# A change to a kernel

A Trainium2 kernel in raw Bass. Each change is traced through the code before it is run; then its result is given, and at the end why.

## The inputs

From the reference program:

~~~python
D_MODEL = 1024
BATCH = 1
SEQ = 256
DEPTH = 1
HEAD_DIM = 64
N_HEADS_MOBA = 8
N_HEADS_SB = 8
MOBA_WIDTH = N_HEADS_MOBA * HEAD_DIM
SB_WIDTH = N_HEADS_SB * HEAD_DIM
N_BRANCHES = 2
IN_WIDTH = 3 * MOBA_WIDTH + 3 * SB_WIDTH + N_BRANCHES * D_MODEL
MOBA_BLOCK = 256
MOBA_TOPK = 3
MOBA_Q_CHUNK = 16
SB_Q_BLOCK = 128
D_FF = 2816
CONV_WIDTH = 3
REL_BUCKETS = 32
REL_MAX_DIST = 128
NORM_EPS = 1e-6
NEG_INF = -1e30
DEPTH_2 = 2
GRID_W = 64
CTX_LEN = 256
EPS = 1e-6
A_WIDTH = D_MODEL // 2
A_CONV_W = 31
B_GROUPS = 4
B_WIDTH = D_MODEL // 2
B_GROUP_DIM = B_WIDTH // B_GROUPS
C_WIDTH = D_MODEL // 2
C_CONV_W = 3
N_Q_HEADS = (D_MODEL // 2) // HEAD_DIM
N_KV_HEADS = max(N_Q_HEADS // 4, 1)
Q_GROUP = N_Q_HEADS // N_KV_HEADS
ATT_WIDTH = N_Q_HEADS * HEAD_DIM
KV_WIDTH = N_KV_HEADS * HEAD_DIM
WINDOW = 128
BLOCK = 128
ROPE_BASE = 10000.0
NEG_INF_2 = -1e30
EVEN_IN = 3 * A_WIDTH + 2 * B_WIDTH
EVEN_MIX = A_WIDTH + B_WIDTH
ODD_MIX = C_WIDTH + ATT_WIDTH
def setup_inputs(seed=0):
    out = dict(first_inputs(seed))
    for name, value in second_inputs(seed + 1).items():
        if name != "x":
            out[name + "_2"] = value
    return out
def setup_inputs(seed=0):
    import zlib
    import numpy as np
    out = dict(_drawn_inputs(seed))
    spreads = {}
    factors = {'b_conv': 4.628,
     'ctx_2': 16.248,
     'c_ctx_2': 7.575,
     'e_norm_2': 8.0,
     'e_b_mod_2': 5.238,
     'e_a_conv_b_2': 8.0,
     'e_a_ln_g_2': 8.0,
     'e_a_ln_b_2': 8.0,
     'e_a_pw_b_2': 8.0,
     'o_norm_2': 7.673,
     'o_b_mod_2': 3.637,
     'o_sink_2': 8.0,
     'final_norm_2': 8.43}
    for name, (base, spread) in spreads.items():
        noise = np.random.default_rng([zlib.crc32(name.encode()), seed]).standard_normal(out[name].shape)
        drawn = base * np.exp(spread * noise) if base else spread * noise
        out[name] = __import__('jax').numpy.asarray(drawn.astype(out[name].dtype))
    for name, factor in factors.items():
        out[name] = (out[name] * factor).astype(out[name].dtype)
    return out
~~~

## The kernel

This version passes the check below. Parts that the changes do not touch are left out, as marked.

~~~python
import numpy as np
from contextlib import ExitStack
import concourse.bass as bass
from concourse import mybir
F32 = mybir.dt.float32
F32R = mybir.dt.float32r
BF16 = mybir.dt.bfloat16
ALU = mybir.AluOpType
ACT = mybir.ActivationFunctionType
AX_X = mybir.AxisListType.X
P = 128
T = 256
D = 1024
KT = D // P
# ... lines 15 to 19 left out
SPL = 3
# ... lines 21 to 24 left out
LIN_QKV, LIN_GATE, LIN_BR, LIN_OUT, LIN_FFN = 0, 12, 20, 24, 28
LIN_EIN = LIN_FFN + 3 * FF_STEPS
LIN_PW = LIN_EIN + 10
LIN_EOUT = LIN_PW + 1
LIN_OIN = LIN_EOUT + 4
LIN_OOUT = LIN_OIN + 13
N_LIN = LIN_OOUT + 4
W_PAIRS = 8
MOD_FIRST = 8
N_MOD = 48
LIN_OPEN = 1
ADA_SC_M, ADA_SH_M, ADA_GT_M, ADA_SH_F, ADA_SC_F, ADA_GT_F = 0, 4, 8, 12, 16, 20
E_SC, E_SH, E_GT, O_SC, O_SH, O_GT = 24, 28, 32, 36, 40, 44
# ... lines 38 to 44 left out
    order = [("lin", 0)] + [("mod", m) for m in range(MOD_FIRST)]
# ... lines 46 to 75 left out
VEC = {}
# ... lines 77 to 88 left out
def build(nc, xs_d, cond_d, vec_d, rel_d, w_d, fw_d, c0_d, c1_d, c2_d, c3_d, diff_d, out_d):
    ctx = ExitStack()
    with ctx:
# ... lines 92 to 94 left out
        def sem(name):
            if name not in sems:
                sems[name] = ctx.enter_context(nc.semaphore(name))
            return sems[name]
# ... lines 99 to 105 left out
        xs = sb("xs", [P, KT, 2 * T])
# ... lines 107 to 118 left out
        rstd = sb("rstd", [P, 2 * T])
        bank = [ctx.enter_context(nc.psum_tensor(f"bank{i}", [P, 512], F32)) for i in range(4)]
        wide = ctx.enter_context(nc.psum_tensor("wide", [P, 4, 512], F32))
# ... lines 122 to 126 left out
        norm_tmp = att[:, 0:2048].rearrange("p (k n) -> p k n", n=T)
        gain_sq = arena[:, 4096:6144].rearrange("p (k n) -> p k n", n=T)
# ... lines 129 to 136 left out
        mix = arena[:, 0:2048]
# ... lines 138 to 143 stand in the diff
        fw = consts[:, 1024:1536]
# ... lines 145 to 170 left out
        def col(name, i):
            return vec[:, bass.ds(VEC[name] + i, 1)]
        def modc(m, t, v=0):
            return modv[:, mod_col(m, t, v):mod_col(m, t, v) + 1]
        def shift_col(base, k, v=0):
            return modc(base + k // 2, k % 2, v)
        def conv_part(t, k, engine):
            acc, src = conv[:, t, :].rearrange("p (s n) -> p s n", s=2), u_pad[:, t, :, k:k + T]
            if t == 3:
                s = 0 if engine == "vector" else 1
                acc, src = acc[:, s, :], src[:, s, :]
            return acc, src
        def mod_row(base, v):
            return modv[:, 4 * base:4 * base + 16].rearrange("p (k v) -> p k v", v=2)[:, :, v]
        class Steps:
            def __init__(self, eng, name):
                self.eng, self.sem, self.base, self.off = eng, sem(name), 0, 0
            def mark(self, ins):
                self.base += 1
                ins.then_inc(self.sem, 1)
# ... lines 191 to 196 left out
            def leave(self, count):
# ... lines 198 to 211 stand in the diff
            def load(r, slot, freed=None):
                if freed is not None:
                    sp.wait_ge(sem("lo_done" if freed[0] == "lin" else "mod_done"), freed[1] + 1)
                src = w_d[bass.ds(r, 1), :, :].rearrange("a p n -> (a p) n")
                sp.dma_start(raw[:, slot, :], src).then_inc(sem(f"arrived{slot}"), 16)
            for r in range(MOD_FIRST + 4):
                load(r, r % RAW, ORDER[r - RAW] if r >= RAW else None)
            sp.wait_ge(sem("mod_done"), MOD_FIRST)
# ... lines 220 to 225 left out
            with sp.Fori(0, FF_STEPS - 1) as i:
                for n, (kind, first, step) in enumerate((("lin", LIN_FFN - 1, 3), ("lin", LIN_FFN, 3),
                                                         ("mod", E_SH, 1), ("lin", LIN_FFN + 1, 3))):
                    load(4 * i + r0 + 3 + n, (r0 + 3 + n) % RAW, (kind, step * i + first))
# ... lines 230 to 239 stand in the diff
            for h in range(NH):
                pool.wait_ge(sem("sb_ln"), h + 1)
                pool.wait_ge(sem("sb_relu"), h + 1)
                nc.gpsimd.tensor_tensor(sb_r, sb_r, sb_t, ALU.add).then_inc(sem("sb_sum"), 1)
                pool.wait_ge(sem("sb_sum"), h + 1)
                nc.gpsimd.tensor_tensor(sb_r, sb_r, past, ALU.mult).then_inc(sem("sb_kept"), 1)
            def product(c):
                pool.wait_ge(sem("gelu_done"), c + 1)
                pool.wait_ge(sem("value_conv"), c + 1)
                nc.gpsimd.tensor_tensor(cv, cv, cg, ALU.mult).then_inc(sem("ffn_mult"), 1)
# ... lines 250 to 274 left out
        def _(act):
# ... lines 276 to 279 left out
            act.dma_start(xs[:, :, 0:T], xs_d[:, :, 0:T]).then_inc(sem("x_loaded"), 16)
            act.dma_start(c0[:, :], c0_d).then_inc(sem("c0_loaded"), 16)
            act.dma_start(vec[:, :], vec_d).then_inc(sem("vec_loaded"), 16)
            def split(j, slot=None, rslot=None, arrived=None):
                if isinstance(j, int):
                    if j >= N_LIN:
                        return
                    r = RAW_OF_LIN[j]
                    slot, rslot, arrived = j % SPL, r % RAW, 16 * (r // RAW + 1)
                act.wait_ge(sem(f"arrived{rslot}"), arrived)
# ... lines 290 to 308 stand in the diff
                out = rstd[:, s * T:(s + 1) * T]
                me.mark(nc.scalar.activation(out, bank[2 + s][:, s * T:(s + 1) * T], ACT.Ln, bias=EPS_AP, scale=1.0 / D))
                me.wait()
                nc.scalar.activation(out, out, ACT.Exp, scale=-0.5).then_inc(sem("rstd_ready"), 1)
            def shift_hi(name):
                n, s, _, (sh, v), before = NORMS[name]
                for k in range(KT):
                    act.wait_ge(sem("normed"), before + k + 1)
                    nc.scalar.activation(h_hi[:, k, s * T:(s + 1) * T], norm_tmp[:, k, :], ACT.Identity,
                                         bias=shift_col(sh, k, v), scale=1.0).then_inc(sem("norm_hi"), 1)
# ... lines 319 to 331 left out
                              ).then_inc(sem(f"trev_loaded{h % TREV}"), 16)
# ... lines 333 to 339 stand in the diff
            split(1)
            with act.Fori(0, 2) as i:
                for n in range(6):
# ... lines 343 to 345 left out
                    act.wait_ge(sem("lin_done"), LIN_OPEN + j + 1)
# ... lines 347 to 350 left out
            act.dma_start(xs[:, :, T:2 * T], xs_d[:, :, T:2 * T]).then_inc(sem("ctx_loaded"), 16)
            for h in range(NH + 1):
                j = LIN_GATE + h
# ... lines 354 to 359 stand in the diff
                        load_trev(h + TREV)
                    if h:
                        act.wait_ge(sem("sb_sum"), h)
                    me.mark(nc.scalar.activation(sb_t, wide[:, 2, 0:384], ACT.Abs))
# ... lines 364 to 394 left out
                    act.wait_ge(sem("lin_done"), LIN_OPEN + j + 1)
# ... lines 396 to 406 left out
            act.dma_start(fw, fw_d).then_inc(sem("c2_loaded"), 16)
# ... lines 408 to 416 stand in the diff
                    nc.scalar.copy(h_hi[:, 4 * n:4 * n + 4, 0:T],
# ... lines 418 to 434 stand in the diff
            act.wait_ge(sem("gate_conv"), 1)
            nc.scalar.activation(cg, cg, ACT.Gelu_apprx_tanh).then_inc(sem("gelu_done"), 1)
            act.wait_ge(sem("ffn_mult"), 1)
            nc.scalar.copy(g_hi[:, :, :], cv).then_inc(sem("g_hi_done"), 1)
            j0, r0 = LIN_FFN + 2, RAW_OF_LIN[LIN_FFN + 2]
            with act.Fori(0, FF_STEPS - 1) as i:
                j = 3 * i + j0
                split(j + 2, (j0 + 2) % SPL, (r0 + 3) % RAW, 16 * i + 16 * ((r0 + 3) // RAW + 1))
                act.wait_ge(sem("lin_done"), LIN_OPEN + j + 1)
# ... lines 444 to 446 left out
                act.wait_ge(sem("lin_done"), LIN_OPEN + j + 2)
# ... lines 448 to 451 left out
                act.wait_ge(sem("ffn_mult"), i + 2)
# ... lines 453 to 464 stand in the diff
            act.wait_ge(sem("both_sums"), 1)
            me.mark(nc.scalar.activation(rstd2, rstd2, ACT.Ln, bias=eps2_col, scale=1.0 / D))
            me.wait()
            me.mark(nc.scalar.activation(rstd2, rstd2, ACT.Exp, scale=-0.5))
            nc.scalar.activation(rstd[:, 0:T], rstd[:, 0:T], ACT.Exp, scale=-0.5).then_inc(sem("rstd_ready"), 1)
# ... lines 470 to 487 left out
            for i in range(10):
# ... lines 489 to 505 left out
                act.wait_ge(sem("lin_done"), LIN_OPEN + LIN_EIN + i + 1)
                src = chunk_banks(i)
                if i < 4 and i % 2 == 0:
                    ins = nc.scalar.copy(u_pad[:, i:i + 2, :, 15:15 + T], src.rearrange("p t (s n) -> p t s n", s=2))
                elif i < 4:
                    if i == 3:
                        act.wait_ge(sem("glu_done"), 1)
                    ins = nc.scalar.activation(glu, src, ACT.Sigmoid)
                elif i < 6:
                    ins = nc.scalar.copy(b_val[:, 2 * (i - 4):2 * (i - 4) + 2, :], src)
                else:
                    t = 2 * (i - 6)
                    ins = nc.scalar.activation(sgate[:, t:t + 2, :], src, ACT.Silu)
                ins.then_inc(sem("ein_evac"), 1)
                if i >= 7:
                    fourier_out(i - 7)
# ... lines 522 to 528 stand in the diff
            act.wait_ge(sem("ln_sumsq"), 1)
            me.mark(nc.scalar.activation(rstd[:, :], bank[3][:, :], ACT.Ln, bias=EPS_AP, scale=1.0 / 512))
            me.wait()
            nc.scalar.activation(rstd[:, :], rstd[:, :], ACT.Exp, scale=-0.5).then_inc(sem("ln_rstd"), 1)
            preload(ACT.Silu)
            silu_at = []
            for t in range(5):
                if t < 4:
                    act.wait_ge(sem("ln_scaled"), t + 1)
                    me.mark(nc.scalar.activation(conv[:, t, :], conv[:, t, :], ACT.Silu, bias=col("ln_b", t),
                                                 scale=col("ln_g", t)))
# ... lines 540 to 547 left out
            act.wait_ge(sem("lin_done"), LIN_OPEN + LIN_PW + 1)
            for t in range(4):
                act.wait_ge(sem("y_b"), t + 1)
# ... lines 551 to 567 stand in the diff
                else:
# ... lines 569 to 575 left out
            def window_pt(p):
                for b in range(2):
                    act.wait_ge(sem("wt_done"), 2 * p + b + 1)
                    if p >= 2:
                        act.wait_ge(sem("wpv_done"), p - 1)
                    nc.scalar.copy(w_pt[p % 2][b], bank[2 + b][:, :]).then_inc(sem("wpt_ready"), 1)
            def oin_evac(c):
                act.wait_ge(sem("lin_done"), LIN_OPEN + LIN_OIN + 3 + c + 1)
                src = wide[:, c % 2, :].rearrange("p (t n) -> p t n", n=T)
                if c < 4:
                    ins = nc.scalar.copy(ccx[:, c:c + 2, 1:1 + T], src)
                elif c < 6:
                    ins = nc.scalar.copy(cb[:, 2 * c - 8:2 * c - 6, :], src)
                elif c < 8:
                    ins = nc.scalar.copy(cg_ag[:, 2 * (c - 6):2 * (c - 6) + 2, :], src)
                else:
                    ins = nc.scalar.activation(cg_ag[:, 2 * (c - 6):2 * (c - 6) + 2, :], src, ACT.Silu)
# ... lines 593 to 595 left out
            for p in range(W_PAIRS):
# ... lines 597 to 600 left out
                for b in range(2):
                    v = 2 * p + b
# ... lines 603 to 613 stand in the diff
            window_pt(W_PAIRS - 1)
            act.wait_ge(sem("y_c"), 1)
            nc.scalar.copy(h_hi[:, 0:4, T:2 * T], y_c).then_inc(sem("yo_hi"), 1)
            for half in range(2):
                if half:
                    oin_evac(9)
                act.wait_ge(sem("y_d"), half + 1)
                nc.scalar.copy(h_hi[:, 4 + 2 * half:6 + 2 * half, T:2 * T],
# ... lines 622 to 629 stand in the diff
            me = Steps(dve, "dve_steps")
            def mod(m, rslot, arrived, j, slot, both=None):
                if both is None:
                    both = E_SC <= m < O_GT
# ... lines 634 to 638 left out
                    dve.wait_ge(sem("lin_done"), LIN_OPEN + j - (SPL - 1))
# ... lines 640 to 659 left out
            def split(j, slot=None, rslot=None, mod_before=None, done=0):
                if isinstance(j, int):
                    if j >= N_LIN:
                        return
                    slot, rslot = j % SPL, RAW_OF_LIN[j] % RAW
                if isinstance(j, int):
                    for mod_before in mods_before(j)[done:]:
                        mod_static(mod_before, j)
                    mod_before = (mods_before(j) or [None])[-1]
                if mod_before is not None:
                    dve.wait_ge(sem("mod_done"), mod_before + 1)
                dve.wait_ge(sem("hi_done"), j + 1)
                nc.vector.tensor_tensor(w_lo[:, slot, :], raw[:, rslot, :], w_hi[:, slot, :].bitcast(F32),
                                        ALU.subtract).then_inc(sem("lo_done"), 1)
            def coefficients(at, gain, scale_cols):
                nc.vector.scalar_tensor_tensor(coef[:, at:at + 8], scale_cols, 1.0, vec[:, VEC[gain]:VEC[gain] + 8],
                                               ALU.add, ALU.mult).then_inc(sem("coef_ready"), 1)
            batches = []
            def mod_bias(m0, m1):
                one = m0 < E_SC or m0 >= O_GT
                dve.wait_ge(sem("mod_done"), m1)
                a, b = 4 * m0, 4 * m1
                dst, bias = modv[:, a:b], vec[:, VEC["mod_bias"] + a:VEC["mod_bias"] + b]
                if one:
                    dst, bias = (z.rearrange("p (c v) -> p c v", v=2)[:, :, 0] for z in (dst, bias))
                nc.vector.tensor_tensor(dst, dst, bias, ALU.add).then_inc(sem("mod_biased"), 1)
                batches.append(m1)
                dve.wait_ge(sem("mod_biased"), len(batches))
# ... lines 688 to 691 left out
                dve.wait_ge(sem("rstd_ready"), n + 1)
# ... lines 693 to 762 left out
            for i in range(4):
                split(LIN_BR + i + 2)
                n, two = i // 2, i % 2
                dve.wait_ge(sem("lin_done"), LIN_OPEN + LIN_BR + i + 1)
                if i == 0:
                    dve.wait_ge(sem("gates_ready"), 1)
                src = wide[:, 2 * two:2 * two + 2, :].rearrange("p b n -> p (b n)")
# ... lines 770 to 773 left out
                else:
                    if n:
                        dve.wait_ge(sem("mixed"), n)
                    nc.vector.tensor_tensor(mix2, src, g, ALU.mult).then_inc(sem("br_evac"), 1)
                    dve.wait_ge(sem("br_evac"), i + 1)
                    nc.vector.tensor_tensor(m, m, mix2, ALU.add).then_inc(sem("mixed"), 1)
                    dve.wait_ge(sem("mixed_hi"), n + 1)
                    nc.vector.tensor_tensor(h_lo[:, 4 * n:4 * n + 4, 0:T], m.rearrange("p (k n) -> p k n", n=T),
                                            h_hi[:, 4 * n:4 * n + 4, 0:T].bitcast(F32),
# ... lines 783 to 810 stand in the diff
            with dve.Fori(0, FF_STEPS - 1) as i:
# ... lines 812 to 826 left out
            nc.vector.tensor_tensor(coef[:, 16:24], coef[:, 16:24], vec[:, VEC["g_final"]:VEC["g_final"] + 8],
                                    ALU.mult).then_inc(sem("coef_ready"), 1)
# ... lines 829 to 833 left out
                        dve.wait_ge(sem("lin_done"), LIN_OPEN + LIN_EIN)
# ... lines 835 to 837 left out
            dve.wait_ge(sem("sumsq"), 4)
# ... lines 839 to 849 left out
                        nc.vector.scalar_tensor_tensor(xs[:, k, 0:T], xs[:, k, 0:T], col("g_final", k), rstd[:, 0:T],
                                                       ALU.mult, ALU.mult).then_inc(sem("final_scaled"), 1)
# ... lines 852 to 880 left out
            for t in range(4):
                if t < 3:
                    dve.wait_ge(sem("pw_tile"), t + 1)
                else:
                    dve.wait_ge(sem("lin_done"), LIN_OPEN + LIN_PW + 1)
                nc.vector.scalar_tensor_tensor(ln_tmp[:, t, :], wide[:, t, :], col("pw_b", t), sgate[:, t, :],
                                               ALU.add, ALU.mult).then_inc(sem("y_a"), 1)
# ... lines 888 to 890 left out
            for t in range(4):
                dve.wait_ge(sem("y_hi"), 5 + t)
# ... lines 893 to 915 stand in the diff
            me.mark(nc.vector.memset(ccx[:, :, 0:1], 0.0))
            me.mark(nc.vector.memset(ccx[:, :, T + 1:T + 2], 0.0))
# ... lines 918 to 949 left out
                    dve.wait_ge(sem("lin_done"), LIN_OPEN + LIN_OIN + 3 + c + 1)
# ... lines 951 to 983 left out
            for half in range(2):
                dve.wait_ge(sem("oin_evac"), 7 + half)
                dve.wait_ge(sem("wpv_done"), 4 if half == 0 else 8)
                yd = rot_tmp[:, 512 * half:512 * (half + 1)]
                nc.vector.tensor_tensor(yd, wide[:, 2 + half, :],
                                        cg_ag[:, 4 + 2 * half:6 + 2 * half, :].rearrange("p t n -> p (t n)"),
                                        ALU.mult).then_inc(sem("y_d"), 1)
                dve.wait_ge(sem("yo_hi"), half + 2)
                nc.vector.tensor_tensor(h_lo[:, 4 + 2 * half:6 + 2 * half, T:2 * T],
                                        yd.rearrange("p (t n) -> p t n", n=T),
# ... lines 994 to 1011 stand in the diff
            ident, ones = c0[:, 0:P], c0[:, P:2 * P]
            def triple(out, w, x, start, stop, skip=False):
                for n, (a, b) in enumerate(((0, 0), (0, 1), (1, 0))):
                    last = mm(out, w[a], x[b], start=start and n == 0, stop=stop and n == 2, skip_group_check=skip)
                return last
            def whl(slot, a, n):
                return w_hi[:, slot, a:a + n], w_lo[:, slot, a:a + n]
            def hhl(k, a, n):
                return h_hi[:, k, a:a + n], h_lo[:, k, a:a + n]
            def features(j, slot, outs, a, n, order=None, ready=None):
                pe.wait_ge(sem("lo_done"), j + 1)
                order = order or [(k, k) for k in range(KT)]
                for m in range(2):
                    for i, (k, hk) in enumerate(order):
                        if ready and m == 0:
                            ready(hk)
                        last = triple(outs[m], whl(slot, 256 * k + P * m, P), hhl(hk, a, n), i == 0, i == KT - 1)
                last.then_inc(sem("lin_done"), 1)
            def tokens(j, slot, outs, a):
                pe.wait_ge(sem("lo_done"), j + 1)
                for m in range(2):
                    for k in range(KT):
                        last = triple(outs[m], hhl(k, a + P * m, P), whl(slot, 256 * k, 256), k == 0, k == KT - 1)
# ... lines 1035 to 1050 stand in the diff
            pe.wait_ge(sem("rel_one"), 1)
# ... lines 1052 to 1059 left out
                    features(j, n % SPL, halves(bank[n % 2]), 0, T, ready=tile_ready("mix") if j == 0 else None)
# ... lines 1061 to 1126 left out
            for i in range(4):
                j = LIN_BR + i
# ... lines 1129 to 1136 stand in the diff
                    out = wide[:, 2 * (i % 2) + m // 2, (m % 2) * T:(m % 2 + 1) * T]
                    for k in range(4):
# ... lines 1139 to 1151 stand in the diff
            def down(j, slot, c):
                pe.wait_ge(sem("lo_done"), j + 1)
                pe.wait_ge(sem("g_lo_done"), c + 1)
                for k in range(2):
                    for m in range(KT):
# ... lines 1157 to 1164 stand in the diff
                pe.wait_ge(sem("value_conv"), i + 1)
                features(j, j0 % SPL, halves(bank[0]), 0, T)
# ... lines 1167 to 1170 left out
            pe.wait_ge(sem("lo_done"), j + 1)
            pe.wait_ge(sem("g_lo_done"), FF_STEPS)
            for m in range(KT):
                for k in range(2):
                    last = triple(wide[:, m // 2, (m % 2) * T:(m % 2 + 1) * T], whl(j % SPL, 1024 * k + P * m, P),
                                  (g_hi[:, k, :], g_lo[:, k, :]), False, True, skip=True)
# ... lines 1177 to 1183 stand in the diff
            pe.wait_ge(sem("c2_loaded"), 48)
# ... lines 1185 to 1215 left out
                    pe.wait_ge(sem("lo_done"), j + 1)
                    for s, ready in enumerate((tile_ready("even_x"), tile_ready("even_ctx"))):
# ... lines 1218 to 1223 left out
                    last.then_inc(sem("lin_done"), 1)
# ... lines 1225 to 1241 left out
            pe.wait_ge(sem("lo_done"), LIN_PW + 1)
            pe.wait_ge(sem("ein_evac"), 10)
            for m in range(4):
                for k in range(4):
                    if m == 0:
# ... lines 1247 to 1266 stand in the diff
                        tile_ready("odd_ctx")(k)
                    triple(wide[:, 2, s * T:(s + 1) * T], whl(j % SPL, 256 * k, P), hhl(k, s * T, T), k == 0, k == KT - 1)
# ... lines 1269 to 1272 left out
            last.then_inc(sem("lin_done"), 1)
            pe.wait_ge(sem("q_raw"), 3)
            pe.wait_ge(sem("rstd_ready"), 6)
# ... lines 1276 to 1282 left out
                    pe.wait_ge(sem("lo_done"), j + 1)
# ... lines 1284 to 1293 left out
                    last.then_inc(sem("lin_done"), 1)
# ... lines 1295 to 1345 left out
            def oout_half(i, half, m, first):
# ... lines 1347 to 1354 left out
            for i in range(2):
                pe.wait_ge(sem("lo_done"), LIN_OOUT + i + 1)
                for m in range(2):
                    oout_half(i, 0, m, m == 0)
            for i in range(2):
# ... lines 1360 to 1370 stand in the diff
    c0 = np.concatenate([np.eye(P), np.ones((P, P))], 1).astype(f)
# ... lines 1372 to 1389 left out
    scale = 1.0 / np.sqrt(T * P)
# ... lines 1391 to 1429 left out
    xs = np.concatenate([x.T.reshape(8, P, T), cx.T.reshape(8, P, T)], 2).transpose(1, 0, 2)
# ... lines 1431 to 1493 left out
~~~

## The check

Each version is built for the chip and then run in the instruction-level simulator with its race detector on. The run must end, and the outputs must be finite and agree with the reference within bounds. A version can fail by a data race, a semaphore race, a deadlock, NaN or inf, wrong values, a read of memory that it has not written, or a refusal by the build. The simulator fills memory that was never written with NaN and refuses most reads of bytes that still belong to an earlier tile.

## Change 1, to the kernel above

~~~diff
--- before.py
+++ after.py
@@ -138,6 +138,7 @@
         mix2 = arena[:, 2048:3072]
         cv = arena[:, 3072:3584].rearrange("p (t n) -> p t n", n=T)
         cg = arena[:, 3584:4096].rearrange("p (t n) -> p t n", n=T)
+        last_x = gain_sq
         cos_l = consts[:, 0:512].rearrange("p (l n) -> p l n", n=T)
         sin_l = consts[:, 512:1024].rearrange("p (l n) -> p l n", n=T)
         dft_d = att[:, 2048:2304]
@@ -198,14 +199,16 @@
                 assert self.base - self.start == self.per, (self.base, self.start, self.per)
                 self.base = self.start + self.per * count
                 self.off = 0
-        NORMS = {"mix": (0, 0, 0, (ADA_SH_M, 0), 0), "even_ctx": (1, 1, 24, (E_SH, 1), 24),
-                 "ffn": (2, 0, 8, (ADA_SH_F, 0), 8), "even_x": (3, 0, 16, (E_SH, 0), 16),
+        NORMS = {"mix": (0, 0, 0, (ADA_SH_M, 0), 0), "ffn": (1, 0, 8, (ADA_SH_F, 0), 8),
+                 "even_ctx": (2, 1, 24, (E_SH, 1), 24), "even_x": (3, 0, 16, (E_SH, 0), 16),
                  "odd_x": (4, 0, 32, (O_SH, 0), 32), "odd_ctx": (5, 1, 40, (O_SH, 1), 40),
                  "last": (6, 0, None, None, None)}
         def square_tmp(name):
-            return gain_sq if name == "odd_ctx" else norm_tmp
-        def squares_before(n):
-            return KT * (n + (n > 3))
+            return gain_sq if name in ("even_ctx", "odd_ctx") else norm_tmp
+        def eout_evacuated(k, s):
+            return 2 * k + s + 1 if k < 6 else 7 + k + 2 * s
+        def eout_k(i, t, s):
+            return slice(s * T, (s + 1) * T), 2 * i + t
         block = ctx.enter_context(nc.Block())
         @block.sync
         def _(sp):
@@ -230,10 +233,10 @@
             r1 = r0 + 3 + 4 * (FF_STEPS - 1)
             for r in range(r1, len(ORDER)):
                 load(r, r % RAW, ORDER[r - RAW])
-            for half in range(2):
-                sp.wait_ge(sem("last_done"), 4 * (half + 1))
-                sp.dma_start(out_d[:, 4 * half:4 * half + 4, :], xs[:, 4 * half:4 * half + 4, 0:T]).then_inc(sem("stored"), 16)
-            sp.wait_ge(sem("stored"), 32)
+            for q in range(4):
+                sp.wait_ge(sem("last_done"), 2 * (q + 1))
+                sp.dma_start(out_d[:, 2 * q:2 * q + 2, :], xs[:, 2 * q:2 * q + 2, 0:T]).then_inc(sem("stored"), 16)
+            sp.wait_ge(sem("stored"), 64)
         @block.gpsimd
         def _(pool):
             pool.memset(zeros[:, :], 0.0).then_inc(sem("zeros_set"), 1)
@@ -290,19 +293,17 @@
                 if not isinstance(j, int) or j >= SPL:
                     act.wait_ge(sem("lin_done"), LIN_OPEN + j - (SPL - 1))
                 nc.scalar.copy(w_hi[:, slot, :], raw[:, rslot, :]).then_inc(sem("hi_done"), 1)
+            def load_ln_exp():
+                nc.scalar.preload_act_table_set("natural_log_exp_and_others")
             preloads = []
             def preload(func):
                 preloads.append(func)
                 c = 39 + len(preloads)
                 me.mark(nc.scalar.activation(small[:, c:c + 1], eps_col, func))
-            def squares(name, ready):
-                n, s = NORMS[name][:2]
-                preload(ACT.Ln)
-                for k in range(KT):
-                    for sname, v in ready(k):
-                        act.wait_ge(sem(sname), v)
-                    nc.scalar.activation(square_tmp(name)[:, k, :], xs[:, k, s * T:(s + 1) * T],
-                                         ACT.Square).then_inc(sem("squares"), 1)
+            def square(name, k):
+                s = NORMS[name][1]
+                nc.scalar.activation(square_tmp(name)[:, k, :], xs[:, k, s * T:(s + 1) * T],
+                                     ACT.Square).then_inc(sem(f"sq_{name}"), 1)
             def rstd_of(name):
                 n, s = NORMS[name][:2]
                 act.wait_ge(sem("sumsq"), n + 1)
@@ -333,7 +334,10 @@
             for h in range(TREV):
                 load_trev(h)
             act.wait_ge(sem("eps_set"), 2)
-            squares("mix", lambda k: [("x_loaded", 16)] if k == 0 else [])
+            load_ln_exp()
+            act.wait_ge(sem("x_loaded"), 16)
+            for k in range(KT):
+                square("mix", k)
             rstd_of("mix")
             shift_hi("mix")
             act.dma_start(consts[:, 0:1152], c1_d[:, 0:1152]).then_inc(sem("c1_loaded"), 16)
@@ -354,6 +358,7 @@
                 if h == 3:
                     act.wait_ge(sem("cond_loaded"), 16)
                     nc.scalar.activation(cond[:, :, :], cond[:, :, :], ACT.Silu).then_inc(sem("cond_ready"), 1)
+                    load_ln_exp()
                 if h < NH:
                     act.wait_ge(sem("qk_done"), h + 1)
                     if h + TREV < NH:
@@ -408,9 +413,10 @@
             for i in range(4):
                 split(LIN_BR + i + 2)
                 if i == 0:
-                    squares("even_ctx", lambda k: [("ctx_loaded", 16)] if k == 0 else [])
-                if i == 2:
-                    rstd_of("even_ctx")
+                    load_ln_exp()
+                    act.wait_ge(sem("ctx_loaded"), 16)
+                    for k in range(KT):
+                        square("even_ctx", k)
                 if i % 2:
                     n = i // 2
                     act.wait_ge(sem("mixed"), n + 1)
@@ -418,17 +424,20 @@
                                    mix[:, 1024 * n:1024 * (n + 1)].rearrange("p (k n) -> p k n", n=T)).then_inc(sem("mixed_hi"), 1)
             for i in range(4):
                 split(LIN_OUT + i + 2)
-            squares("ffn", lambda k: [("out_evac", k + 1)])
+                for k in range(2 * i, 2 * i + 2):
+                    act.wait_ge(sem("out_evac"), k + 1)
+                    square("ffn", k)
             rstd_of("ffn")
             shift_hi("ffn")
-            def conv_first(which, dst, c):
+            rstd_of("even_ctx")
+            def conv_first(which, dst, c, src=None):
                 for t in range(2):
                     tile = 2 * c + t + (22 if which else 0)
-                    nc.scalar.activation(dst[:, t, :], bank[which][:, t * T:(t + 1) * T], ACT.Identity,
+                    nc.scalar.activation(dst[:, t, :], (src or bank[which])[:, t * T:(t + 1) * T], ACT.Identity,
                                          bias=col("b_conv", tile), scale=col("w_conv", 88 + tile)).then_inc(sem("tap2"), 1)
             split(LIN_FFN + 2)
             act.wait_ge(sem("lin_done"), LIN_OPEN + LIN_FFN + 1)
-            conv_first(0, cv, 0)
+            conv_first(0, cv, 0, bank[2])
             split(LIN_FFN + 3)
             act.wait_ge(sem("lin_done"), LIN_OPEN + LIN_FFN + 2)
             conv_first(1, cg, 0)
@@ -453,12 +462,12 @@
                 act.wait_ge(sem("lin_done"), LIN_OPEN + j + 3)
                 nc.scalar.copy(g_hi[:, :, :], cv).then_inc(sem("g_hi_done"), 1)
             split(LIN_EIN + 1)
-            preload(ACT.Ln)
+            load_ln_exp()
             for k in range(KT):
                 act.wait_ge(sem("ffn_down_evac"), k + 1)
-                nc.scalar.activation(norm_tmp[:, k, :], xs[:, k, 0:T], ACT.Square).then_inc(sem("squares"), 1)
+                nc.scalar.activation(norm_tmp[:, k, :], xs[:, k, 0:T], ACT.Square).then_inc(sem("sq_even_x"), 1)
                 nc.scalar.activation(gain_sq[:, k, :], xs[:, k, 0:T], ACT.Square,
-                                     scale=col("g_final", k)).then_inc(sem("squares"), 1)
+                                     scale=col("g_final", k)).then_inc(sem("sq_even_x"), 1)
             act.wait_ge(sem("sumsq"), 4)
             nc.scalar.activation(rstd[:, 0:T], bank[2][:, 0:T], ACT.Ln, bias=EPS_AP,
                                  scale=1.0 / D).then_inc(sem("sumsq_read"), 1)
@@ -522,7 +531,7 @@
                 if i >= 6:
                     fourier_evac(i - 6)
             fourier_out(3)
-            preload(ACT.Ln)
+            load_ln_exp()
             for t in range(4):
                 act.wait_ge(sem("centered"), t + 1)
                 nc.scalar.activation(ln_tmp[:, t, :], conv[:, t, :], ACT.Square).then_inc(sem("ln_squares"), 1)
@@ -551,17 +560,26 @@
                 nc.scalar.copy(h_hi[:, t, :], y_b[:, t, :]).then_inc(sem("y_hi"), 1)
             act.wait_ge(sem("u_lo"), 4)
             act.dma_start(c3, c3_d).then_inc(sem("c3_loaded"), 16)
+            load_ln_exp()
+            def odd_square(s, k):
+                act.wait_ge(sem("eout_evac"), eout_evacuated(k, s))
+                square("odd_ctx" if s else "odd_x", k)
             for i in range(4):
                 split(LIN_EOUT + i + 2)
-            squares("odd_x", lambda k: [("eout_evac", 2 * k + 2)])
-            squares("odd_ctx", lambda k: [])
+                for k in range(2 * i, 2 * i + 2):
+                    for s in range(2 if i < 3 else 1):
+                        odd_square(s, k)
             rstd_of("odd_x")
+            shift_hi("odd_x")
+            split(LIN_OIN + 2)
+            odd_square(1, 6)
+            odd_square(1, 7)
             rstd_of("odd_ctx")
-            shift_hi("odd_x")
             shift_hi("odd_ctx")
             for i in range(3):
                 j = LIN_OIN + i
-                split(j + 2)
+                if i:
+                    split(j + 2)
                 act.wait_ge(sem("lin_done"), LIN_OPEN + j + 1)
                 if i < 2:
                     nc.scalar.copy(q_raw[:, 512 * i:512 * (i + 1)], wide[:, i, :]).then_inc(sem("q_raw"), 1)
@@ -603,11 +621,11 @@
                     nc.scalar.activation(w_prob[p % 2][b], bank[b][:, :], ACT.Exp, bias=small[:, 16 + v:17 + v], scale=QK,
                                          accum_out=small[:, 32 + b:33 + b]).then_inc(sem("wexp"), 1)
                 nc.scalar.activation(small[:, 34:36], small[:, 38:40], ACT.Exp).then_inc(sem("wexp"), 1)
-                if p:
-                    window_pt(p - 1)
                 if p == W_PAIRS - 1:
                     act.wait_ge(sem("oin_evac"), 6)
                     nc.scalar.activation(cg_ag[:, 0:4, :], cg_ag[:, 0:4, :], ACT.Silu).then_inc(sem("silu_gates"), 1)
+                if p:
+                    window_pt(p - 1)
                 if p + 1 not in (1, 3):
                     oin_evac(p + 1)
             split(LIN_OOUT + 1)
@@ -622,8 +640,13 @@
                                rot_tmp[:, 512 * half:512 * (half + 1)].rearrange("p (t n) -> p t n", n=T)
                                ).then_inc(sem("yo_hi"), 1)
             split(LIN_OOUT + 2)
+            load_ln_exp()
             split(LIN_OOUT + 3)
-            squares("last", lambda k: [("oout_evac", k + 1)])
+            for k in range(KT):
+                act.wait_ge(sem("oout_evac"), k + 1)
+                square("last", k)
+                nc.scalar.activation(last_x[:, k, :], xs[:, k, 0:T], ACT.Copy,
+                                     scale=col("final_norm", k)).then_inc(sem("last_scaled"), 1)
             rstd_of("last")
         @block.vector
         def _(dve):
@@ -783,28 +806,34 @@
                                             ALU.subtract).then_inc(sem("mixed_lo"), 1)
             for i in range(4):
                 split(LIN_OUT + i + 2)
-                dve.wait_ge(sem("lin_done"), LIN_OPEN + LIN_OUT + i + 1)
+                if i < 3:
+                    dve.wait_ge(sem("lin_done"), LIN_OPEN + LIN_OUT + i + 1)
                 for t in range(2):
                     k = 2 * i + t
+                    if k == 6:
+                        dve.wait_ge(sem("out_half"), 1)
+                    if k == 7:
+                        dve.wait_ge(sem("lin_done"), LIN_OPEN + LIN_OUT + 4)
                     nc.vector.scalar_tensor_tensor(xs[:, k, 0:T], bank[i % 2][:, t * T:(t + 1) * T], shift_col(ADA_GT_M, k),
                                                    xs[:, k, 0:T], ALU.mult, ALU.add).then_inc(sem("out_evac"), 1)
             norm("ffn", 2)
-            def conv_taps(which, dst, c):
+            def conv_taps(which, dst, c, src=None):
+                src = src or bank[which]
                 dve.wait_ge(sem("tap2"), 4 * c + 2 * which + 2)
                 for t in range(2):
                     tile = 2 * c + t + (22 if which else 0)
-                    me.mark(nc.vector.scalar_tensor_tensor(dst[:, t, 1:T], bank[which][:, t * T:(t + 1) * T - 1],
+                    me.mark(nc.vector.scalar_tensor_tensor(dst[:, t, 1:T], src[:, t * T:(t + 1) * T - 1],
                                                            col("w_conv", 44 + tile), dst[:, t, 1:T], ALU.mult, ALU.add))
                 me.wait()
                 for t in range(2):
                     tile = 2 * c + t + (22 if which else 0)
-                    ins = nc.vector.scalar_tensor_tensor(dst[:, t, 2:T], bank[which][:, t * T:(t + 1) * T - 2],
+                    ins = nc.vector.scalar_tensor_tensor(dst[:, t, 2:T], src[:, t * T:(t + 1) * T - 2],
                                                          col("w_conv", tile), dst[:, t, 2:T], ALU.mult, ALU.add)
                     if t == 0:
                         me.mark(ins)
                 ins.then_inc(sem("gate_conv" if which else "value_conv"), 1)
             split(LIN_FFN + 2)
-            conv_taps(0, cv, 0)
+            conv_taps(0, cv, 0, bank[2])
             split(LIN_FFN + 3)
             conv_taps(1, cg, 0)
             j0, r0 = LIN_FFN + 2, RAW_OF_LIN[LIN_FFN + 2]
@@ -893,23 +922,32 @@
                 nc.vector.tensor_tensor(h_lo[:, t, :], y_b[:, t, :], h_hi[:, t, :].bitcast(F32),
                                         ALU.subtract).then_inc(sem("y_lo"), 1)
             split(LIN_PW + 2)
+            def eout_evac(i, t, s):
+                c, k = eout_k(i, t, s)
+                nc.vector.scalar_tensor_tensor(xs[:, k, c], wide[:, 2 * (i % 2) + t, c], shift_col(E_GT, k, s),
+                                               xs[:, k, c], ALU.mult, ALU.add).then_inc(sem("eout_evac"), 1)
+            dve.wait_ge(sem("final_scaled"), KT)
             for i in range(4):
                 split(LIN_EOUT + i + 2)
-                dve.wait_ge(sem("lin_done"), LIN_OPEN + LIN_EOUT + i + 1)
-                for t in range(2):
-                    for s in range(2):
-                        k = 2 * i + t
-                        c = slice(s * T, (s + 1) * T)
-                        if i == 0 and t == 0 and s == 0:
-                            dve.wait_ge(sem("final_scaled"), KT)
-                        nc.vector.scalar_tensor_tensor(xs[:, k, c], wide[:, 2 * (i % 2) + t, c], shift_col(E_GT, k, s),
-                                                       xs[:, k, c], ALU.mult, ALU.add).then_inc(sem("eout_evac"), 1)
-            mod_bias(36, 44)
-            coefficients(32, "o_norm", mod_row(O_SC, 0))
-            coefficients(40, "o_norm", mod_row(O_SC, 1))
+                if i < 3:
+                    dve.wait_ge(sem("lin_done"), LIN_OPEN + LIN_EOUT + i + 1)
+                    for t in range(2):
+                        for s in range(2):
+                            eout_evac(i, t, s)
+                if i == 2:
+                    mod_bias(36, 44)
+                    coefficients(32, "o_norm", mod_row(O_SC, 0))
+                    coefficients(40, "o_norm", mod_row(O_SC, 1))
+            for t in range(2):
+                dve.wait_ge(sem("eout_x"), t + 1)
+                eout_evac(3, t, 0)
             norm("odd_x", 7)
+            dve.wait_ge(sem("lin_done"), LIN_OPEN + LIN_EOUT + 4)
+            for t in range(2):
+                eout_evac(3, t, 1)
+            split(LIN_OIN + 2)
             norm("odd_ctx", 7)
-            for i in range(3):
+            for i in (1, 2):
                 split(LIN_OIN + i + 2)
             neg_sink = small[:, 8:16]
             me.mark(nc.vector.tensor_scalar(neg_sink, vec[:, VEC["sink"]:VEC["sink"] + 8], -1.0, None, ALU.mult))
@@ -994,18 +1032,24 @@
                                         h_hi[:, 4 + 2 * half:6 + 2 * half, T:2 * T].bitcast(F32),
                                         ALU.subtract).then_inc(sem("yo_lo"), 1)
             split(LIN_OOUT + 2)
-            split(LIN_OOUT + 3)
             mod_bias(44, 48)
             for i in range(4):
-                dve.wait_ge(sem("lin_done"), LIN_OPEN + LIN_OOUT + i + 1)
+                if i < 3:
+                    dve.wait_ge(sem("lin_done"), LIN_OPEN + LIN_OOUT + i + 1)
                 for t in range(2):
                     k = 2 * i + t
+                    if k == 6:
+                        dve.wait_ge(sem("oout_half"), 1)
+                    if k == 7:
+                        dve.wait_ge(sem("lin_done"), LIN_OPEN + LIN_OOUT + 4)
                     nc.vector.scalar_tensor_tensor(xs[:, k, 0:T], bank[i % 2][:, t * T:(t + 1) * T], shift_col(O_GT, k),
                                                    xs[:, k, 0:T], ALU.mult, ALU.add).then_inc(sem("oout_evac"), 1)
+                if i == 0:
+                    split(LIN_OOUT + 3)
             dve.wait_ge(sem("rstd_ready"), 7)
+            dve.wait_ge(sem("last_scaled"), KT)
             for k in range(KT):
-                nc.vector.scalar_tensor_tensor(xs[:, k, 0:T], xs[:, k, 0:T], col("final_norm", k), rstd[:, 0:T],
-                                               ALU.mult, ALU.mult).then_inc(sem("last_done"), 1)
+                nc.vector.tensor_tensor(xs[:, k, 0:T], last_x[:, k, :], rstd[:, 0:T], ALU.mult).then_inc(sem("last_done"), 1)
         @block.tensor
         def _(pe):
             mm = nc.tensor.matmul
@@ -1035,16 +1079,28 @@
                 last.then_inc(sem("lin_done"), 1)
             def halves(b):
                 return b[:, 0:T], b[:, T:2 * T]
-            def sum_squares(name):
+            def sum_squares(name, ks=range(KT)):
                 n, s = NORMS[name][:2]
-                if n and s == 0:
-                    pe.wait_ge(sem("rstd_ready"), n)
-                for k in range(KT):
-                    pe.wait_ge(sem("squares"), squares_before(n) + k + 1)
+                for k in ks:
+                    pe.wait_ge(sem(f"sq_{name}"), k + 1)
                     last = mm(bank[2 + s][:, s * T:(s + 1) * T], ones, square_tmp(name)[:, k, :], start=(k == 0), stop=(k == KT - 1))
                     if n == 0 and k == 0:
                         last.then_inc(sem("lin_done"), LIN_OPEN)
-                last.then_inc(sem("sumsq"), 1)
+                    if k == KT - 1:
+                        last.then_inc(sem("sumsq"), 1)
+            def staggered(j, first, second, ready):
+                pe.wait_ge(sem("lo_done"), j + 2)
+                for k in range(KT):
+                    ready(k)
+                    for n, outs in ((0, first), (1, second[:1])):
+                        for m, out in enumerate(outs):
+                            last = triple(out, whl((j + n) % SPL, 256 * k + P * m, P), hhl(k, 0, T), k == 0 and m == 0,
+                                          k == KT - 1, skip=True)
+                            if k == KT - 1 and n == 0 and m == 1:
+                                last.then_inc(sem("lin_done"), 1)
+                for k in range(KT):
+                    last = triple(second[1], whl((j + 1) % SPL, 256 * k + P, P), hhl(k, 0, T), k == 0, k == KT - 1)
+                last.then_inc(sem("lin_done"), 1)
             def tile_ready(name):
                 return lambda k: pe.wait_ge(sem("norm_lo"), NORMS[name][4] + k + 1)
             pe.wait_ge(sem("rel_loaded"), 32)
@@ -1129,8 +1185,6 @@
                 pe.wait_ge(sem("lo_done"), j + 1)
                 if i == 0:
                     pe.wait_ge(sem("att_lo"), 4)
-                if i == 2:
-                    sum_squares("even_ctx")
                 if i >= 2:
                     pe.wait_ge(sem("br_evac"), i - 1)
                 for m in range(4):
@@ -1139,13 +1193,34 @@
                         last = triple(out, whl(j % SPL, 512 * k + P * m, P), hhl(4 * (i % 2) + k, T, T), k == 0, k == 3)
                 last.then_inc(sem("lin_done"), 1)
             pe.wait_ge(sem("gate_evac"), 8)
-            for i in range(4):
+            for half in range(2):
+                pe.wait_ge(sem("mixed_lo"), half + 1)
+                for i in range(2):
+                    j = LIN_OUT + i
+                    if not half:
+                        pe.wait_ge(sem("lo_done"), j + 1)
+                    for m in range(2):
+                        for k in range(4 * half, 4 * half + 4):
+                            last = triple(halves(bank[i])[m], whl(j % SPL, 256 * k + P * m, P), hhl(k, 0, T),
+                                          m == 0 and k == 0, k == KT - 1, skip=True)
+                    if half:
+                        last.then_inc(sem("lin_done"), 1)
+            for i in (2, 3):
                 j = LIN_OUT + i
-                if i >= 2:
-                    pe.wait_ge(sem("out_evac"), 2 * (i - 1))
-                features(j, j % SPL, halves(bank[i % 2]), 0, T,
-                         ready=None if i else lambda k: pe.wait_ge(sem("mixed_lo"), k // 4 + 1))
-            sum_squares("ffn")
+                pe.wait_ge(sem("out_evac"), 2 * (i - 1))
+                if i == 2:
+                    features(j, j % SPL, halves(bank[0]), 0, T)
+                    sum_squares("ffn", range(4))
+                    continue
+                pe.wait_ge(sem("lo_done"), j + 1)
+                for m in range(2):
+                    for k in range(KT):
+                        last = triple(halves(bank[1])[m], whl(j % SPL, 256 * k + P * m, P), hhl(k, 0, T), k == 0, k == KT - 1)
+                    last.then_inc(sem("lin_done" if m else "out_half"), 1)
+            sum_squares("ffn", (4, 5))
+            sum_squares("even_ctx", range(4))
+            sum_squares("ffn", (6, 7))
+            sum_squares("even_ctx", range(4, KT))
             pe.wait_ge(sem("zeros_set"), 1)
             for b in range(4):
                 mm(wide[:, b, :], zeros[:, 0:P], zeros[:, :], start=True, stop=False, skip_group_check=True)
@@ -1157,8 +1232,7 @@
                         last = triple(wide[:, m // 2, (m % 2) * T:(m % 2 + 1) * T], whl(slot, 1024 * k + P * m, P),
                                       (g_hi[:, k, :], g_lo[:, k, :]), False, True, skip=True)
                 last.then_inc(sem("lin_done"), 1)
-            features(LIN_FFN, LIN_FFN % SPL, halves(bank[0]), 0, T, ready=tile_ready("ffn"))
-            features(LIN_FFN + 1, (LIN_FFN + 1) % SPL, halves(bank[1]), 0, T)
+            staggered(LIN_FFN, halves(bank[2]), halves(bank[1]), tile_ready("ffn"))
             j0, r0 = LIN_FFN + 2, RAW_OF_LIN[LIN_FFN + 2]
             with pe.Fori(0, FF_STEPS - 1) as i:
                 j = 3 * i + j0
@@ -1177,7 +1251,7 @@
                 if m % 2:
                     last.then_inc(sem("down_bank" if m < KT - 1 else "lin_done"), 1)
             for k in range(KT):
-                pe.wait_ge(sem("squares"), squares_before(3) + 2 * k + 2)
+                pe.wait_ge(sem("sq_even_x"), 2 * k + 2)
                 mm(bank[2][:, 0:T], ones, norm_tmp[:, k, :], start=(k == 0), stop=(k == KT - 1))
                 last = mm(bank[3][:, 0:T], ones, gain_sq[:, k, :], start=(k == 0), stop=(k == KT - 1))
             last.then_inc(sem("sumsq"), 1)
@@ -1247,20 +1321,34 @@
                         pe.wait_ge(sem("u_lo"), k + 1)
                     last = triple(wide[:, m, :], whl(LIN_PW % SPL, 512 * k + P * m, P), hhl(k, 0, 2 * T), k == 0, k == 3)
                 last.then_inc(sem("pw_tile" if m < 3 else "lin_done"), 1)
-            for i in range(4):
+            order = [(k, (k + 4) % KT) for k in range(KT)]
+            for i in range(3):
                 j = LIN_EOUT + i
                 b = 2 * (i % 2)
                 if i >= 2:
                     pe.wait_ge(sem("eout_evac"), 4 * (i - 1))
-                features(j, j % SPL, (wide[:, b, :], wide[:, b + 1, :]), 0, 2 * T, [(k, (k + 4) % KT) for k in range(KT)],
+                features(j, j % SPL, (wide[:, b, :], wide[:, b + 1, :]), 0, 2 * T, order,
                          None if i else lambda hk: pe.wait_ge(sem("y_lo"), (hk + 4) % KT + 1))
-            sum_squares("odd_x")
-            sum_squares("odd_ctx")
-            pe.wait_ge(sem("eout_evac"), 16)
-            for i in range(2):
-                features(LIN_OIN + i, (LIN_OIN + i) % SPL, halves(wide[:, i, :]), 0, T, ready=None if i else tile_ready("odd_x"))
+            j = LIN_EOUT + 3
+            pe.wait_ge(sem("lo_done"), j + 1)
+            pe.wait_ge(sem("eout_evac"), 8)
+            for s in range(2):
+                for m in range(2):
+                    for n, (k, hk) in enumerate(order):
+                        last = triple(wide[:, 2 + m, s * T:(s + 1) * T], whl(j % SPL, 256 * k + P * m, P),
+                                      hhl(hk, s * T, T), n == 0, n == KT - 1)
+                    last.then_inc(sem("eout_x" if s == 0 else "lin_done" if m else "eout_ctx"), 1)
+                    if s == 0 and m == 0:
+                        sum_squares("odd_x", range(6))
+                    if s == 1 and m == 0:
+                        sum_squares("odd_x", (6, 7))
+                        sum_squares("odd_ctx", range(6))
+            pe.wait_ge(sem("eout_evac"), 12)
+            staggered(LIN_OIN, halves(wide[:, 0, :]), halves(wide[:, 1, :]), tile_ready("odd_x"))
+            sum_squares("odd_ctx", (6, 7))
             j = LIN_OIN + 2
             pe.wait_ge(sem("lo_done"), j + 1)
+            pe.wait_ge(sem("eout_evac"), 16)
             for s in range(2):
                 for k in range(KT):
                     if s:
@@ -1360,11 +1448,16 @@
                 for m in range(2):
                     last = oout_half(i, 1, m, False)
                 last.then_inc(sem("lin_done"), 1)
-            for i in range(2, 4):
-                j = LIN_OOUT + i
-                pe.wait_ge(sem("oout_evac"), 2 * (i - 1))
-                features(j, j % SPL, halves(bank[i % 2]), T, T)
-            sum_squares("last")
+            pe.wait_ge(sem("oout_evac"), 2)
+            features(LIN_OOUT + 2, (LIN_OOUT + 2) % SPL, halves(bank[0]), T, T)
+            j = LIN_OOUT + 3
+            pe.wait_ge(sem("oout_evac"), 4)
+            pe.wait_ge(sem("lo_done"), j + 1)
+            for m in range(2):
+                for k in range(KT):
+                    last = triple(halves(bank[1])[m], whl(j % SPL, 256 * k + P * m, P), hhl(k, T, T), k == 0, k == KT - 1)
+                last.then_inc(sem("lin_done" if m else "oout_half"), 1)
+                sum_squares("last", range(6) if m == 0 else (6, 7))
 def shape_constants():
     f = np.float32
     i, j = np.meshgrid(np.arange(P), np.arange(P), indexing="ij")
~~~

### Trace

1. The hunks, in order.
- `last_x = gain_sq`, arena 4096:6144.
- `NORMS` swaps `ffn` (n=1) and `even_ctx` (n=2); `even_ctx` squares go to `gain_sq`; `eout_evacuated` added.
- SP: four stores, `last_done` 2,4,6,8, `stored` 64.
- ACT: `load_ln_exp`, `square` with `sq_{name}` semaphores; `rstd_of("even_ctx")` moves after `shift_hi("ffn")`; first `conv_first` reads `bank[2]`; odd squares interleaved; Silu moved; `last_x` Copy with scale.
- DVE: `out_half`, `oout_half`, `eout_x` waits; `conv_taps` on `bank[2]`; `eout_evac` reordered; final `tensor_tensor`.
- PE: `sum_squares` split and without its `rstd_ready` wait; `staggered`; LIN_OUT, LIN_EOUT+3, LIN_OOUT+3 rewritten.

2. Half-bank signals on `bank[1]`. `bank[1]` is `[P, 512]` F32, one 2 KiB bank, and `halves` gives columns 0:256 and 256:512 of it. For j = LIN_OUT+3 the PE loop runs m=0, does `last.then_inc(sem("lin_done" if m else "out_half"), 1)`, then issues 24 matmuls for m=1 into `bank[1][:, 256:512]` with no wait. DVE at k=6 does `dve.wait_ge(sem("out_half"), 1)` and reads `bank[1][:, 0:256]`. Does anything hold that read behind m=1? The `lin_done >= LIN_OPEN + LIN_OUT + 4` wait comes only at k=7. The earlier DVE work (i=2 evacuation, `split(LIN_OUT+5)`) needs only chunk LIN_OUT+2 finished, so DVE can stand at `out_half` when it fires. The Trainium skill, "PSUM — Partial Sum Buffer", states that a TensorE write and a VectorE read of one bank and quadrant collide even at disjoint columns. All 128 partitions are used on both sides. The read and the m=1 writes are unordered: a bank conflict.

3. The same form at LIN_OOUT+3. DVE k=6 reads `bank[1][:, 0:256]` after `oout_half`. PE after m=0 runs `sum_squares("last", range(6))`, which needs `sq_last` 6, that is `oout_evac` 6 (k=0..5), then starts m=1 into `bank[1][:, 256:512]`. The k=6 read is increment 7, which PE does not wait for before m=1. Unordered again. For LIN_EOUT+3, `eout_evac(3, t, 0)` reads `wide[:, 2+t, 0:T]` after `eout_x` t+1; PE's s=1 writes `wide[:, 2+m, T:2T]`, the same banks. s=1,m=0 follows s=0,m=1 with no wait, so the read of `wide[:, 2]` is unordered with it. s=1,m=1 follows `sum_squares("odd_x", (6, 7))`, which needs `eout_evac` 14, so `wide[:, 3]` is ordered.

4. `sumsq` order. PE closes mix (1), ffn at k=7 (2), even_ctx at k=7 (3). `rstd_of` waits `n + 1`: ffn 2, even_ctx 3. `rstd_ready` increments: mix 1, ffn 2, even_ctx 3, even_x 4, odd_x 5, odd_ctx 6, last 7, matching `n + 1` at line 692 and the constants 6 and 7. The order of `norm("even_ctx")` on DVE is left out.

5. Removed `rstd_ready` wait, `bank[2][:, 0:T]` reuse. ffn sums wait `sq_ffn`, issued on ACT after `rstd_of("mix")`, whose Ln is completed by `me.wait()`. Same for `last` after `rstd_of("odd_x")`. Closed by ACT's `me.wait()` ahead of the squares. `staggered(LIN_FFN, halves(bank[2]), ...)` overwrites `bank[2]` after `ready(0)` = `norm_lo` 9, which follows `rstd_ready` 2, so the Ln read is done. `bank[3]` is written by the even_ctx sums and read by `rstd_of("even_ctx")` after `sumsq` 3; ACT's ffn Ln reads `bank[2]` meanwhile, another bank.

6. `staggered` into `bank[1]`: previous reader is DVE k=7 (`out_evac` 8); PE passed `sq_ffn` 8, which follows `out_evac` 8. Written-bits: `first[0]` starts at k=0, `first[1]` has start False and overwrites on cleared bits; `second[0]` starts in its own bank and finishes at k=7 before `second[1]` starts and clears bits only. Sums are right. `lin_done` gets two increments, as the two removed `features` did. LIN_OUT halves: one start per bank, disjoint columns, also right.

7. Deadlock at `lo_done >= j + 2` in `staggered(LIN_FFN)`: `split(LIN_OUT+5)` = LIN_FFN+1 (24+5 = 29). ACT's wait is `lin_done >= 1 + 29 - 2 = 28`, which is chunk 26 = LIN_OUT+2 done (1+26+1). It comes after squares k=4,5 need `out_evac` 6, which DVE gives at i=2. PE's `sum_squares("ffn", range(4))` needs only ACT i=0,1. LIN_OUT halves need `lo_done` for LIN_OUT+1 before chunk LIN_OUT ends: `split(LIN_BR+5)` waits `lin_done` 24, chunk 22. `split(LIN_OUT+2)` waits 25, chunk 23. `split(LIN_OUT+3)` waits 26, chunk 24, after half 1. No cycle among these.

8. `gain_sq` for even_ctx: written on ACT at LIN_BR i=0 into arena 4096:6144; `mix`, `mix2`, `cv`, `cg` lie below 4096. Whether another name used 4096:6144 before or during the branch phase (the gates `g`) is in lines left out. The later even_x write to `gain_sq` follows `rstd_of("even_ctx")`, so `sumsq` 3. `last_x` is written by ACT at the end, read after `last_scaled` 8; other users of those bytes in the odd layer are left out.

9. `eout_evacuated`: k<6 gives 2k+s+1 (1..12), (6,0)=13, (7,0)=14, (6,1)=15, (7,1)=16, matching DVE's order. `sq_odd_ctx` counts k=0..7 in order. ACT's i=3 `split(LIN_OIN+1)` waits chunk LIN_EOUT+2; `split(LIN_OIN+2)` waits chunk LIN_EOUT+3, whose last group needs `sq_odd_x` 8, issued earlier. DVE reaches `split(LIN_OIN+2)` after `norm("odd_x")`; ACT gives it after `shift_hi("odd_x")`. PE's staggered LIN_OIN needs `lo_done` for OIN+1, given at DVE i=3. `wide[:,0]`, `wide[:,1]` readers end at `eout_evac` 12, waited. `eout_ctx` is never waited on, which blocks nothing.

10. Tail. `last_done` 2(q+1) covers tiles 2q, 2q+1 on the FIFO DVE; `stored` reaches 64. The final write of `xs` follows `last_scaled` 8 and `rstd_ready` 7, after both ACT reads. DVE's `split(LIN_OOUT+3)` after i=0 gives `lo_done` before PE needs it. The body of `preload_act_table_set` and the builder's treatment of Copy with a pointer scale are not printed; the Trainium skill, "ScalarE activation tables: per-element evaluation and per-set limits", says Copy gets its own operand handling without giving the rule. `src or bank[which]` tests a tensor handle for truth; that behaviour is also unseen.

11. Weighing. Counts, accumulation flags and wait cycles close on the printed lines. Build questions in step 10 stay open and would be met first if real. The printed fault is the half-bank signal: DVE reading `bank[1][:, 0:256]` after `out_half` while PE writes the other half of that bank, first at LIN_OUT+3, and the same form again at LIN_EOUT+3 (`wide[:, 2]` after `eout_x`) and LIN_OOUT+3 (`bank[1]` after `oout_half`). No semaphore orders those pairs on any schedule. The bytes are disjoint, so a byte-only detector could let it through, but the check counts a bank conflict as a race. The forecast is a data race.

Verdict before the run: it fails with a data race (chance of passing: 30 in 100).

### Result

The version failed with a data race.

~~~text
PsumBankConflict: PSUM bank conflict (core 0): DVE READ(bank1) and the earlier PE WRITE(bank1) both use PSUM bank 1, partitions 0-31, and nothing orders them: the earlier instruction is PE instruction #1501 and engine DVE is only synchronized with PE instructions through #1477.
Prior Instruction I-4784 :  PE Matmult out=[dt.float32@bank1_set+256:[[512, 128], [1, 256]]] in=[dt.float32r@h_hi_set+3584:[[4096, 128], [1, 256]], dt.float32r@w_lo_set+1920:[[6144, 128], [1, 128]]] start_tensor_calc=False stop_tensor_calc=True tile_size=(128, 128) tile_position=(0, 0)  update:S[lin_done]++1
Current Instruction I-2198 : DVE TensorScalarPtr wait:S[out_half]>=1 out=[dt.float32@xs_set+3072:[[4096, 128], [1, 256]]] in=[dt.float32@bank1_set:[[512, 128], [1, 256]], dt.float32@modv_set+44:[[192, 128], [1, 1]], dt.float32@xs_set+3072:[[4096, 128], [1, 256]]] op0=AluOpType.mult reverse0=False op1=AluOpType.add reverse1=False apply_transpose=False is_tensor_scalar_addr=False is_scalar_tensor_tensor=True is_tensor_tensor_scan=False negate_second_output=False  update:S[out_evac]++1
~~~

## Trying a fix

Step 2 found it: DVE's read of `bank1` columns 0:256 waits `out_half`, while PE #1501, writing from column 256, is past the #1477 DVE knows. Step 3 names the same slip after `eout_x` and `oout_half`; PE must wait for each read.

~~~diff
--- before.py
+++ after.py
@@ -1218,4 +1218,6 @@
                         last = triple(halves(bank[1])[m], whl(j % SPL, 256 * k + P * m, P), hhl(k, 0, T), k == 0, k == KT - 1)
                     last.then_inc(sem("lin_done" if m else "out_half"), 1)
+                    if m == 0:
+                        pe.wait_ge(sem("out_evac"), 7)
             sum_squares("ffn", (4, 5))
             sum_squares("even_ctx", range(4))
@@ -1335,4 +1337,6 @@
             for s in range(2):
                 for m in range(2):
+                    if s:
+                        pe.wait_ge(sem("eout_evac"), 13 + m)
                     for n, (k, hk) in enumerate(order):
                         last = triple(wide[:, 2 + m, s * T:(s + 1) * T], whl(j % SPL, 256 * k + P * m, P),
@@ -1459,4 +1463,6 @@
                 last.then_inc(sem("lin_done" if m else "oout_half"), 1)
                 sum_squares("last", range(6) if m == 0 else (6, 7))
+                if m == 0:
+                    pe.wait_ge(sem("oout_evac"), 7)
 def shape_constants():
     f = np.float32
~~~

Counts 7, 13, 14 and 7 are the reads of the first halves, so PE writes each second half after them. Those reads wait only for signals PE has already sent, and the splits ahead of them need older chunks, so no cycle appears. The half signals stay. The remaining risk is a fault hidden behind the first: likely candidates are other users of the `last_x` bytes and the reordered norms, which rest on left-out lines. Chance of passing: 72 in 100.

The patched version passed the check.

The run confirms that the patched version passes the simulator check; it was not run on a chip. The patch cures the fault and gives up the overlap of those reads with the second-half matmuls into the same bank. "PE must wait for each read" is too strong: another PSUM bank would also do. The `13 + m` wait adds nothing at m=1, already held by `sum_squares("odd_x", (6, 7))`. No hunk was tested alone.

## Why change 1 failed

The rule comes from the Trainium skill, "PSUM — Partial Sum Buffer": two engines that access one bank and quadrant at the same time collide even at different columns. Before the change, the reported DVE read stood behind `dve.wait_ge(sem("lin_done"), LIN_OPEN + LIN_OUT + i + 1)`, which fires after both halves.

A run on a chip could go wrong where the two accesses overlap in time: that page reports a `PSUM_COLLISION` error and mostly wrong data for colliding readers (not run on a chip).

The trace in hindsight. Step 2 decided it, and it holds. Step 3's two further conflicts were not reached by the failing run; the patched version orders both, at LIN_EOUT+3 and LIN_OOUT+3. The failing run got past the build, which settles step 10: `load_ln_exp`, the Copy with a pointer scale and `src or bank[which]` were accepted. It also settles step 11: the detector does not judge by bytes alone. Steps 4 and 8 rested on left-out lines (the place of `norm("even_ctx")`, other users of `gain_sq`); the patched version's simulator run found no fault there.

To carry over. When a change signals a PSUM result early, partway through a group of matmuls, check which bank the remaining matmuls write. If it is the bank and quadrant the reader takes, disjoint columns do not separate them; a different bank, a different quadrant or a wait does.
